# A change to a kernel

A Trainium2 kernel in Tile. Each change is traced through the code before it is run; then its result is given, and at the end why.

## The inputs

From the reference program:

~~~python
D_MODEL = 1024
BATCH = 1
SEQ = 512
DEPTH = 2
HEAD_DIM = 64
N_SB_HEADS = 4
N_MOBA_HEADS = 4
N_MLA_HEADS = 4
N_NSA_HEADS = 4
N_MEM_HEADS = 4
MEM_LEN = 256
BRANCH_W = 4 * HEAD_DIM
N_BRANCHES = 5
Q_BLOCK = 128
MOBA_BLOCK = 256
MOBA_TOPK = 3
MLA_Q_RANK = 256
MLA_KV_RANK = 128
MLA_NOPE = 64
MLA_ROPE = 32
MLA_V = 64
ROPE_THETA = 10000.0
NSA_CMP_LEN = 32
NSA_CMP_STRIDE = 16
NSA_SEL_LEN = 64
NSA_TOPN = 16
NSA_WINDOW = 512
NSA_PHI_HIDDEN = 128
N_GROUPS = 4
EXPERTS_PER_GROUP = 4
N_EXPERTS = N_GROUPS * EXPERTS_PER_GROUP
D_EXPERT = 256
TOPK_IN_GROUP = 2
DEEPNORM_ALPHA = (2.0 * DEPTH) ** 0.25
DEEPNORM_BETA = (8.0 * DEPTH) ** -0.25
LN_EPS = 1e-5
RMS_EPS = 1e-6
NEG = -1e30
BIG = 1e30
IN_TOTAL = sum(IN_SIZES)
IN_SPLITS = tuple(int(c) for c in np.cumsum(IN_SIZES)[:-1])
kernel_name = 'hybrid_gated_sparse_mixers_hmoe'
~~~

The reference program's inputs, by name, type and shape:

~~~text
x: float32 [1, 512, 1024]
mem: float32 [1, 256, 1024]
w_in: float32 [2, 1024, 2860]
g_cq: float32 [2, 256]
g_ckv: float32 [2, 128]
w_uq: float32 [2, 256, 384]
w_ukv: float32 [2, 128, 512]
nsa_pe: float32 [2, 32, 64]
w_phi_k1: float32 [2, 2048, 128]
w_phi_k2: float32 [2, 128, 64]
w_phi_v1: float32 [2, 2048, 128]
w_phi_v2: float32 [2, 128, 64]
w_mem_kv: float32 [2, 1024, 512]
w_br: float32 [2, 5, 256, 1024]
w_gate: float32 [2, 5, 1024, 1024]
b_gate: float32 [2, 5, 1024]
w_out: float32 [2, 1024, 1024]
ln1_g: float32 [2, 1024]
ln1_b: float32 [2, 1024]
w_rg: float32 [2, 1024, 4]
b_rg: float32 [2, 4]
w_re: float32 [2, 4, 1024, 4]
b_re: float32 [2, 4, 4]
w_up: float32 [2, 16, 1024, 512]
w_down: float32 [2, 16, 256, 1024]
ln2_g: float32 [2, 1024]
ln2_b: float32 [2, 1024]
~~~

## The kernel

This version passes the check below. Parts that the changes do not touch are left out, as marked.

~~~python
import math
from contextlib import ExitStack
import numpy as np
import concourse.bass as bass
import concourse.tile as tile
from concourse import mybir
F32 = mybir.dt.float32
F32R = mybir.dt.float32r
BF16 = mybir.dt.bfloat16
I32 = mybir.dt.int32
U32 = mybir.dt.uint32
AF = mybir.ActivationFunctionType
ALU = mybir.AluOpType
AX = mybir.AxisListType
P = 128
D = 1024
S = 512
NT = 4
KT = 8
DEPTH = 2
# ... lines 21 to 26 left out
CAP = 112
NE = 16
DE = 256
SLOPES = [2.0 ** (-2.0 * (h + 1)) for h in range(4)]
def host_constants():
# ... lines 32 to 42 left out
    half = 16
# ... lines 44 to 60 left out
    c["iota"] = np.tile(np.arange(CAP, dtype=np.float32), (P, 1))
    return c
class Trunk:
    def __init__(self, tc, A, C, out, dbg=None, upto=None):
        self.tc, self.nc, self.A, self.C, self.out = tc, tc.nc, A, C, out
# ... lines 66 to 73 left out
    def sb(self, pool, shape, tag, dt=F32):
        return pool.tile(shape, dt, tag=tag, name=self.nm(tag))
    def ps(self, tag, shape=(P, 512)):
        return self.pp[tag].tile(list(shape), F32, tag=tag, name=self.nm(tag))
    def hi(self, out, in_, scale=None, eng="act"):
        nc = self.nc
        if eng == "act":
            if scale is None:
                nc.scalar.copy(out, in_)
            elif isinstance(scale, float):
                nc.scalar.activation(out, in_, AF.Copy, scale=scale)
            else:
                nc.scalar.activation(out, in_, AF.Copy, scale=scale)
        else:
            if scale is None:
                nc.vector.tensor_copy(out, in_)
            else:
                nc.vector.tensor_scalar(out, in_, scale, None, ALU.mult)
    def lo(self, out, in_, hi, scale=None, eng="dve"):
        nc = self.nc
        e = nc.vector if eng == "dve" else nc.gpsimd
        if scale is None:
            e.tensor_tensor(out, in_, hi.bitcast(F32), ALU.subtract)
        else:
            e.scalar_tensor_tensor(out, in_, scale, hi.bitcast(F32), ALU.mult, ALU.subtract)
    def mm(self, out, lhsT, rhs, start, stop):
        self.nc.tensor.matmul(out, lhsT, rhs, start=start, stop=stop)
# ... lines 101 to 104 left out
    def tr(self, out, in_, k=P):
        self.nc.tensor.transpose(out, in_, self.ident[:k, :k])
    def load_w(self, src, shape, tag="rw", pool=None):
        t = self.sb(pool or self.wp, [P, 1024 if tag == "rw" else 256], tag)
# ... lines 109 to 123 left out
        self.lo(l, raw, h, eng=eng)
# ... lines 125 to 127 left out
    def fm_tile(self, wh, wl, M=P, N=S, x=None, cut=1):
# ... lines 129 to 156 left out
        its = [(g, kk) for g in range(2) for kk in range(4)]
# ... lines 158 to 174 left out
    def k_pair(self, ps, n=S):
# ... lines 176 to 183 left out
    def v_split(self, ps, nh=4):
# ... lines 185 to 189 left out
    def score_block(self, i, L, passes, strip, slope=1.0, gate=None, causal=False):
# ... lines 191 to 199 left out
        st = self.sb(self.ap, [P, 4], "st")
# ... lines 201 to 215 left out
        t = self.ps("pt")
# ... lines 217 to 227 left out
        o = self.sb(self.gp, [P, 2, S], "oh", F32R)
# ... lines 229 to 233 left out
        return self.sb(self.gp, [P, S], "oo")
    def pt_tiles(self):
        h = self.sb(self.ap, [P, 13 * P], "pth", F32R)
        l = self.sb(self.ap, [P, 13 * P], "ptl", F32R)
        return h, l
    def causal_dst(self, pt, i, rev=False):
# ... lines 240 to 251 left out
    def causal_head(self, passes, vt, strip=0, slope=1.0):
        pt = self.pt_tiles()
# ... lines 254 to 257 left out
        pv = self.ps("pv")
# ... lines 259 to 263 left out
    def mem_kv(self, l):
        A = self.A
        self.mk, self.mv = [], []
        mt = [self.sb(self.ap, [P, 2, MEM], "qk", F32R) for _ in range(KT)]
        for t in range(2):
            raw = self.load_w(A["mem"][0, t * P : (t + 1) * P, :], (D,))
            for g in range(2):
                x = self.ps(("pt", "s")[t])
                for j in range(4):
                    k = 4 * g + j
                    self.tr(x[:, j * P : (j + 1) * P], raw[:, k * P : (k + 1) * P])
                for j in range(4):
                    h = mt[4 * g + j][:, 0, t * P : (t + 1) * P]
                    self.hi(h, x[:, j * P : (j + 1) * P])
                    self.lo(mt[4 * g + j][:, 1, t * P : (t + 1) * P], x[:, j * P : (j + 1) * P], h)
        yield
        x = [self._K([m[:, i] for m in mt]) for i in range(2)]
        w = A["w_mem_kv"][l]
        for _ in self.tm_chunk(w, 256, lambda t, ps: self.mv.append(self.v_split(ps)), x, 2):
            pass
        yield
        for j in range(2):
            h, lw = self.split_w(self.load_w(self.cols(w, j * P, P), (KT, P)))
            self.mk += self.k_pair(self.fm_tile(h, lw, N=MEM, x=x), MEM)
        yield
# ... lines 289 to 299 left out
    def mem_att(self, l, out):
        for pr in range(2):
            o32 = self.o_tile()
            out.append(o32)
            for hh in range(2):
                h = 2 * pr + hh
                q, k = self.mq[h], self.mk[h]
                pt = self.pt_tiles()
# ... lines 308 to 310 left out
                pv = self.ps("pv")
# ... lines 312 to 317 left out
    def sb_v(self, l, outer="k"):
        self.sv = []
        yield from self.tm_chunk(self.A["w_in"][l], 512, lambda t, ps: self.sv.append(self.v_split(ps)), outer=outer)
# ... lines 321 to 328 left out
        for _ in self.fm_chunk(w, 0, useq):
            pass
        yield
        for _ in self.fm_chunk(w, 256, usek):
            pass
        yield
    def sb_att(self, l, out):
        nc = self.nc
        for pr in range(2):
            o32 = self.o_tile()
            out.append(o32)
            for hh in range(2):
                h = 2 * pr + hh
                passes = self.std_passes(self.sq[h], self.sk[h])
                pt = self.pt_tiles()
# ... lines 344 to 358 left out
                pv = self.ps("pv")
# ... lines 360 to 371 left out
        for _ in self.fm_chunk(w, 768, useq):
            pass
        yield
        for _ in self.fm_chunk(w, 1024, usek):
            pass
        yield
        for _ in self.tm_chunk(w, 1280, lambda t, ps: self.bv.append(self.v_split(ps))):
            pass
        yield
    def moba_att(self, l, out):
        for pr in range(2):
            o32 = self.o_tile()
            out.append(o32)
            for hh in range(2):
                h = 2 * pr + hh
                q, k = self.bq[h], self.bk[h]
                pv = self.causal_head(self.std_passes(q, k), lambda j: self.bv[j][:, h, :], 0, SLOPES[h])
# ... lines 389 to 391 left out
    def mla_qkv(self, l):
# ... lines 393 to 418 left out
        u = self.sb(self.wp, [P, 2, 1024], "wh", F32R)
# ... lines 420 to 436 left out
        gp = self.ps("s")
# ... lines 438 to 452 left out
                cc[j] = self.sb(self.ap, [P, 2, S], "cp", F32R)
# ... lines 454 to 511 left out
    def mla_att(self, l, out):
        for pr in range(2):
            o32 = self.o_tile()
            out.append(o32)
            for hh in range(2):
# ... lines 517 to 522 left out
                pv = self.causal_head(passes, lambda j: self.lv[j][:, h, :], 1)
# ... lines 524 to 617 left out
        for _ in self.fm_chunk(w, 1952, useq):
            pass
        yield
    def nsa_att(self, l, out):
# ... lines 622 to 638 left out
        st = self.sb(self.ap, [P, 3, 16], "cst")
# ... lines 640 to 650 left out
        pc = self.sb(self.ap, [P, 2, S], "cp", F32R)
        self.to_pt(sc, 4, [pc[:, m, :].rearrange("p (b q) -> p b q", q=P) for m in range(2)])
        for pr in range(2):
            o32 = self.o_tile()
            out.append(o32)
            for hh in range(2):
# ... lines 657 to 659 left out
                for m in range(2):
                    pt = self.pt_tiles()
# ... lines 662 to 666 left out
                pv = self.ps("pv")
                self.mm(pv, self.vc[:, h, :], pc[:, 0, :], True, False)
                self.mm(pv, self.vc[:, h, :], pc[:, 1, :], False, False)
                for m in range(2):
                    self.causal_pv(pv, pts[m], lambda j, m=m: self.nv[j][:, m, :], False, m == 1)
                self.pv_out(pv, o32, self.H2[hh])
                yield
            self.dump(f"o_nsa{pr}_{l}", o32)
    def gates(self, l, b, o, first):
        nc, A = self.nc, self.A
        if first:
            self.mg = self.sb(self.base, [P, KT, S], "mg")
        os = [self.o_split(x) for x in o]
        for f in range(KT):
            bh, bl = self.split_w(self.load_w(A["w_br"][l, b][:, f * P : f * P + P].rearrange("(k p) f -> p k f", p=P), (2, P), "rb", self.gp), "bh", pool=self.gp)
            h, lw = self.split_w(self.load_w(self.cols(A["w_gate"][l, b], f * P, P), (KT, P)))
            gp = self.fm_tile(h, lw)
            t = self.sb(self.gp, [P, S], "gt")
            nc.scalar.activation(t, gp, AF.Tanh, bias=self.bgh[:, b * 8 + f : b * 8 + f + 1], scale=0.5)
            bp = self.ps("f")
            for k in range(2):
                self.mm3(bp, bh[:, k, :], bl[:, k, :], *os[k], k == 0, k == 1)
            m = self.mg[:, f, :]
            if first:
                nc.vector.scalar_tensor_tensor(m, t, 1.0, bp, ALU.add, ALU.mult)
            else:
                nc.vector.scalar_tensor_tensor(t, t, 1.0, bp, ALU.add, ALU.mult)
                i = nc.gpsimd.tensor_tensor(m, m, t, ALU.add)
                if l == 0 and b in (1, 2):
                    self.fill_rows(8 * b - 8 + f, i)
            yield
    def setup(self):
        nc, C = self.nc, self.C
        cp = self.cp
        def ld(name, shape, src=None, tag=None):
            t = cp.tile(shape, F32, tag=tag or name, name=tag or name)
            nc.sync.dma_start(t, C[name] if src is None else src)
            return t
        self.ident = ld("mats", [P, P], C["mats"][:, 0, :], "ident")
        self.zeros = cp.tile([P, 1], F32, tag="zeros", name="zeros")
        nc.vector.memset(self.zeros, 0.0)
        self.ones = cp.tile([P, 2], F32, tag="ones", name="ones")
        nc.vector.memset(self.ones, 1.0)
        self.mhalf = cp.tile([P, 16], F32, tag="mhalf", name="mhalf")
        nc.vector.memset(self.mhalf, -0.5)
        self.onesb = cp.tile([P, P], BF16, tag="onesb", name="onesb")
        nc.vector.memset(self.onesb, 1.0)
        self.trib = cp.tile([P, P], BF16, tag="trib", name="trib")
        self.gate = cp.tile([P, NT, 12], F32, tag="gate", name="gate")
        self.ld = ld
    def setup_rest(self):
        C, ld = self.C, self.ld
# ... lines 719 to 725 left out
        self.nc.sync.dma_start(tri, C["mats"][:, 1, :])
        self.nc.vector.tensor_copy(self.trib, tri)
    def layer_cols(self, l):
# ... lines 729 to 735 left out
        ps = self.ps("f")
        self.nc.tensor.transpose(ps[:, 0:59], r[0:59, :], self.ident[:59, :59])
        self.pcol = self.sb(self.rp, [P, 59], "pcol")
        nc.vector.tensor_copy(self.pcol, ps[:, :59])
        self.bgh = self.sb(self.rp, [P, 40], "bgh")
        nc.vector.tensor_scalar(self.bgh, ps[:, :40], 0.5, None, ALU.mult)
    def x_tile(self, src, t, tag="f"):
        for g in range(2):
            x = self.ps(tag)
            for j in range(4):
                self.tr(x[:, j * P : (j + 1) * P], src[:, (4 * g + j) * P : (4 * g + j + 1) * P])
            v = x.rearrange("p (k q) -> p k q", q=P)
            h = self.xh[:, 4 * g : 4 * g + 4, t * P : (t + 1) * P]
            self.hi(h, v)
            self.lo(self.xl[:, 4 * g : 4 * g + 4, t * P : (t + 1) * P], v, h)
    @staticmethod
    def weave(*parts):
        at = sorted(((j + 0.5 + 0.01 * i) / n, i) for i, (g, n) in enumerate(parts) for j in range(n))
        for _, i in at:
            next(parts[i][0], None)
        for g, _ in parts:
            for _ in g:
                pass
    def start(self, l):
        A = self.A
        if l == 0:
            self.new_x()
            xs = []
            for t in range(NT):
                xs.append(self.sb(self.ap, [P, D], ("pth", "ptl", "cp", "cp")[t]))
                self.nc.sync.dma_start(xs[t], A["x"][0, t * P : (t + 1) * P, :])
            for t in range(NT):
                self.x_tile(xs[t], t, ("f", "pv")[t % 2] if t < 0 else "f")
            kv, q = self.mem_kv(l), self.mem_q(l)
            next(q)
            next(kv)
            next(q)
            self.setup_rest()
            for _ in kv:
                pass
            self.layer_cols(l)
# ... lines 777 to 790 stand in the diff
        seq = [(4, self.mem_att, 4), (0, self.sb_att, 4), (1, self.moba_att, 4), (2, self.mla_att, 4), (3, self.nsa_att, 4)]
        nxt = [(self.sb_qkv, 2), (self.moba_qkv, 3), (self.mla_qkv, 8), (self.nsa_qkv, 4), None]
        outs = []
        for n, (b, att, na) in enumerate(seq):
            outs.append((b, []))
            parts = [(att(l, outs[n][1]), na)]
            if n > 0:
                parts.append((self.gates(l, *outs[n - 1], n == 1), 8))
            if nxt[n] is not None:
                parts.append((nxt[n][0](l), nxt[n][1]))
            self.weave(*parts)
        return outs[-1]
# ... lines 803 to 805 left out
    def fill_rows(self, n, after):
        with self.tc.issue_after(after.ins):
            self.nc.gpsimd.dma_start(self.xd[n * CAP : (n + 1) * CAP, :].rearrange("p (a c) -> p a c", c=S),
                                     self.rope[:CAP].unsqueeze(1).to_broadcast([CAP, 2, S]))
    def norm(self, st, eps=LN_EPS):
        nc = self.nc
        mv = self.sb(self.rp, [P, 4], "mv")
        nc.vector.bn_aggr(mv[:, 0:2], st)
        nc.vector.tensor_scalar(mv[:, 1:2], mv[:, 1:2], eps, None, ALU.add)
        nc.gpsimd.tensor_tensor(mv[:, 2:3], mv[:, 1:2], self.mhalf[:, 0:1], ALU.pow)
        nc.vector.tensor_scalar(mv[:, 0:1], mv[:, 0:1], -1.0, None, ALU.mult)
        nc.vector.tensor_tensor(mv[:, 3:4], mv[:, 0:1], mv[:, 2:3], ALU.mult)
        return mv[:, 0:1], mv[:, 2:3], mv[:, 3:4]
# ... lines 819 to 821 left out
    def ln_params(self, which, l, pool, tag):
        t = self.sb(pool, [P, 2, D], tag)
        for j, n in enumerate(("g", "b")):
            self.nc.scalar.dma_start(t[:, j, :], self.A[f"ln{which}_{n}"][l].unsqueeze(0).to_broadcast([P, D]))
        return t[:, 0, :], t[:, 1, :]
    def w_out(self, l, h_dram):
# ... lines 828 to 830 left out
        last = self.nwh + self.neh
        pieces = [(p, k) for p in range(2) for k in range(KT)]
        wt = {}
        def weights(n):
            while len(wt) < min(n, len(pieces)):
                p, k = pieces[len(wt)]
                tag, pool = self.hl_slot()
                h, lw = self.split_w(self.load_w(w[k * P : (k + 1) * P, :], (1, D)), tag, "pool" if (p, k) in self.wo_pool else "dve", pool)
# ... lines 839 to 842 left out
        for f in range(KT):
            self.hi(mh[:, f, :], mg[:, f, :], 0.5)
            self.lo(ml[:, f, :], mg[:, f, :], mh[:, f, :], 0.5)
        self.h1 = self.sb(self.base, [P, NT, D], "mg")
        self.route_start()
        with tc.tile_pool(name=f"hr{l}", bufs=1, reuse_waits="tile") as hrp:
            hrp = self.bufs(hrp)
            hrs, todo = {}, []
            def rows(t):
                hrs[t] = self.sb(hrp, [P, D], "hr")
                nc.scalar.dma_start(hrs[t], h_dram[t * P : (t + 1) * P, :])
            def tick(n=1):
                for x in list(todo):
                    x[0] -= n
                    while x[0] <= 0:
                        d = next(x[1], None)
# ... lines 859 to 862 left out
            for p in range(2):
                ts = (2 * p, 2 * p + 1)
                o = {(t, half): self.ps("pv" if t % 2 and half else "f") for t in ts for half in range(2)}
                def mul(t, half, k):
                    c = slice(512 * half, 512 * half + 512)
                    sl = slice(t * P, (t + 1) * P)
                    self.mm3(o[t, half], mh[:, k, sl], ml[:, k, sl], wt[p, k][0][:, c], wt[p, k][1][:, c], k == 0, k == KT - 1)
                    tick()
                for k in range(KT - last):
# ... lines 872 to 875 left out
                    if p == 0 and k == 0:
                        self.load_pieces(l, self.BUFS["rp"])
                        self.router_w(l, hrp)
                        gb = self.ln_params(1, l, hrp, "lnp")
                        rows(0)
                        rows(1)
                weights(8 * p + KT)
                for t in ts:
                    g = self.rows_done(t, [o[t, half] for half in range(2)], hrs[t], gb, hrp)
                    for half in range(2):
                        for k in range(KT - last, KT):
                            mul(t, half, k)
                            if p == 0 and t % 2 and half:
                                weights(8 + k - (KT - last))
                        if half == 0:
                            todo.append([next(g), g])
# ... lines 892 to 899 left out
    def rows_done(self, t, o, hr, gb, pool):
        nc = self.nc
        st = self.sb(self.rp, [P, 2, 6], "bst")
        lp = self.ps("pt")
        xT = []
        for half in range(2):
# ... lines 906 to 911 left out
        for half in range(2):
# ... lines 913 to 935 left out
    def router_w(self, l, pool):
# ... lines 937 to 941 left out
        rb = self.sb(pool, [P, 20], "h1T")
# ... lines 943 to 947 left out
        for k in range(KT):
            self.mm(o[:, :20], self.pcol[:, 51 + k : 52 + k].to_broadcast([P, P]), raw[:, k, :], k == 0, k == KT - 1)
        for k in range(KT):
            self.mm(o[:, 32:52], self.ones[:, 0:1].to_broadcast([P, P]), self.wr[:, k, :], k == 0, k == KT - 1)
        self.rb = self.sb(pool, [P, 2, 20], "rb")
        nc.vector.tensor_tensor(self.rb[:, 0, :], o[:, :20], rb, ALU.add)
        nc.vector.tensor_copy(self.rb[:, 1, :], o[:, 32:52])
    def logits_in(self, x, half, pool):
        xT = self.sb(pool, [P, 4, P], "h1T")
        ps = self.ps("s")
        for j in range(4):
            k = 4 * half + j
            self.tr(ps[:, j * P : (j + 1) * P], x[:, k * P : (k + 1) * P])
        self.nc.scalar.copy(xT, ps.rearrange("p (k q) -> p k q", q=P))
        return xT
    def logits(self, o, xT, half):
        for j in range(4):
            k = 4 * half + j
            self.mm(o[:, :20], xT[:, j, :], self.wr[:, k, :], k == 0, k == KT - 1)
    def route_start(self):
        rp = self.rp
        self.lg = self.sb(rp, [P, NT, 20], "lg")
        self.gm = self.sb(rp, [P, NT], "gm")
        self.ev = self.sb(rp, [P, NT, 2], "ev")
        self.M = self.sb(rp, [P, NT, 2, 16], "M")
        self.own = self.sb(rp, [P, NT, 16], "own")
        self.sidx = self.sb(rp, [P, NT, 2], "sidx", I32)
        self.cb = self.sb(rp, [P, NT + 1, 16], "cb", BF16)
        self.nc.vector.memset(self.cb[:, 0, :], 0.0)
        self.scat = []
    def first_max(self, v, mx):
        V = self.nc.vector
        k = self.sb(self.rp, [P, 5], "gk")
        V.tensor_reduce(mx, v, AX.X, ALU.max)
        V.scalar_tensor_tensor(k[:, 0:4], v, mx, self.prio[:, 12:], ALU.is_equal, ALU.mult)
        V.tensor_reduce(k[:, 4:5], k[:, 0:4], AX.X, ALU.max)
        return k
    def route(self, t, lg):
        rp, V = self.rp, self.nc.vector
        goh = self.sb(rp, [P, 4], "goh")
        k = self.first_max(lg[:, 0:4], self.gm[:, t : t + 1])
        V.tensor_scalar(goh, k[:, 0:4], k[:, 4:5], -3.0e38, ALU.not_equal, ALU.mult)
        el = self.sb(rp, [P, 16], "el")
        V.tensor_tensor(el.rearrange("p (g e) -> p g e", g=4), lg[:, 4:20].rearrange("p (g e) -> p g e", g=4),
                        goh.unsqueeze(2).to_broadcast([P, 4, 4]), ALU.add)
        M, v, z = self.M[:, t], self.sb(rp, [P, 2, 8], "v8"), self.sb(rp, [P, 2, 16], "z")
# ... lines 994 to 997 left out
        for c in range(2):
            V.tensor_scalar(M[:, c], z[:, 1], v[:, 1, c : c + 1], None, ALU.is_equal)
        V.tensor_copy(self.ev[:, t], v[:, 0, 0:2])
        mb = self.sb(rp, [P, 16], "mb", BF16)
        V.tensor_tensor(mb, M[:, 0], M[:, 1], ALU.add)
        V.tensor_tensor(self.cb[:, t + 1, :], self.cb[:, t, :], mb, ALU.add)
        return mb
    def places(self, t, mb):
        nc, rp = self.nc, self.rp
        V = nc.vector
        M = self.M[:, t]
        rk = self.ps("pt")
        self.mm(rk[:, :16], self.onesb, self.cb[:, t, :], True, False)
        self.mm(rk[:, :16], self.trib, mb, False, True)
        slot, tmp = self.sb(rp, [P, 16], "slot"), self.sb(rp, [P, 2, 16], "rtmp")
        rank = tmp[:, 0]
        V.tensor_scalar(slot, rk[:, :16], float(self.cap), 65536.0, ALU.is_ge, ALU.mult)
        V.tensor_tensor(rank, rk[:, :16], self.vec[:, 8:24], ALU.add)
        V.tensor_tensor(slot, slot, rank, ALU.add)
        V.scalar_tensor_tensor(self.own[:, t], mb, -65536.0, slot, ALU.mult, ALU.add)
        si = self.sb(rp, [P, 2], "si")
        V.tensor_tensor(tmp, M, slot.unsqueeze(1).to_broadcast([P, 2, 16]), ALU.mult)
        V.tensor_reduce(si, tmp, AX.X, ALU.add)
        self.routed = V.tensor_copy(self.sidx[:, t, :], si)
        for c in range(2):
            i = nc.gpsimd.indirect_dma_start(
                out=self.xd[:, :], out_offset=bass.IndirectOffsetOnAxis(ap=self.sidx[:, t, c : c + 1], axis=0),
                in_=self.h1[:, t, :], in_offset=None, bounds_check=NE * CAP - 1, oob_is_err=False)
            for o in self.scat:
                self.tc.declare_no_dep(i.ins, o.ins, reason="rows of other tokens")
            self.scat.append(i)
    def route_rest(self):
        nc, rp = self.nc, self.rp
        V = nc.vector
        tot = self.ps("pt")
        self.mm(tot[:, :16], self.onesb, self.cb[:, NT, :], True, True)
        cnt = self.sb(rp, [P, 2], "cnt")
        V.tensor_reduce(cnt[:, 0:1], tot[:, :16], AX.X, ALU.max)
        self.cnt = self.sb(rp, [P, 1], "cnti", I32)
        V.tensor_copy(self.cnt, cnt[:, 0:1])
        tmp = self.sb(self.ep, [P, NT, 2, 16], "rbig")
        tm2 = self.sb(self.ep, [P, NT, 2, 16], "rbig")
        w = self.sb(rp, [P, 8, NT, 2], "rw")
        V.tensor_tensor(tmp, self.M, self.own.unsqueeze(2).to_broadcast([P, NT, 2, 16]), ALU.mult)
        V.tensor_reduce(w[:, 0], tmp, AX.X, ALU.add)
        V.tensor_tensor(tm2, self.M.rearrange("p t c e -> p (t c) e"), self.vec[:, 8:24].unsqueeze(1).to_broadcast([P, NT * 2, 16]), ALU.mult)
        V.tensor_reduce(w[:, 1], tm2, AX.X, ALU.add)
        V.tensor_scalar(w[:, 3], w[:, 0], 0.0, None, ALU.is_ge)
        V.tensor_scalar(w[:, 2], w[:, 0], 0.0, 65536.0, ALU.min, ALU.add)
# ... lines 1047 to 1052 stand in the diff
        nc.scalar.activation(eg, eg, AF.Exp)
        V.tensor_reduce(w[:, 4, :, 0], eg, AX.X, ALU.add)
        e = w[:, 5]
        V.tensor_tensor(e, self.ev, self.ev[:, :, 0:1].to_broadcast([P, NT, 2]), ALU.subtract)
        nc.scalar.activation(e, e, AF.Exp)
        V.tensor_reduce(w[:, 4, :, 1], e, AX.X, ALU.add)
        V.tensor_tensor(w[:, 6, :, 0], w[:, 4, :, 0], w[:, 4, :, 1], ALU.mult)
        V.reciprocal(w[:, 6, :, 0], w[:, 6, :, 0])
        V.tensor_tensor(e, e, w[:, 6, :, 0:1].to_broadcast([P, NT, 2]), ALU.mult)
        wo = w[:, 7]
        self.wc = self.sb(rp, [P, NT, 2], "wc")
# ... lines 1064 to 1075 stand in the diff
        return t
    def past_capacity(self, l):
        nc, A = self.nc, self.A
        for t in range(NT):
            h1T = self.yb[:, 3, :].rearrange("p (k q) -> p k q", k=KT)
            w1 = self.yb[:, 1, :]
            for g in range(2):
                ps = self.ps("f")
                for j in range(4):
                    self.tr(ps[:, j * P : (j + 1) * P], self.h1[:, t, (4 * g + j) * P : (4 * g + j + 1) * P])
                nc.scalar.copy(h1T[:, 4 * g : 4 * g + 4, :], ps.rearrange("p (k q) -> p k q", q=P))
            for e in range(NE):
                up = self.ps("f")
                for j in range(4):
                    w = w1.rearrange("p (k f) -> p k f", k=2)
# ... lines 1091 to 1101 stand in the diff
                    nc.sync.dma_start(w1, A["w_down"][l, e, P * j : P * j + P, :])
                    for half in range(2):
                        self.mm(y[half], hT[:, j * P : (j + 1) * P], w1[:, 512 * half : 512 * half + 512], j == 0, j == 1)
                for half in range(2):
                    c = slice(512 * half, 512 * half + 512)
                    nc.vector.scalar_tensor_tensor(self.h1[:, t, c], y[half], self.ow[:, t, e : e + 1], self.h1[:, t, c], ALU.mult, ALU.add)
    def load_pieces(self, l, n):
# ... lines 1109 to 1115 stand in the diff
                nc.sync.dma_start(v, A["w_up"][l, e, 256 * j : 256 * j + 256, :].rearrange("(k p) f -> p k f", p=P))
            else:
                v = t.rearrange("p (k f) -> p k f", k=1)
                nc.sync.dma_start(v, A["w_down"][l, e, P * (j - 4) : P * (j - 3), :].rearrange("(k p) f -> p k f", p=P))
            self.pieces.append(v)
    def hl_slot(self):
        self.nhi += 1
        return ("wh", self.wp) if (self.nhi - 1) % (self.nwh + self.neh) < self.nwh else ("eh", self.pre)
    def expert_split(self, n):
        if n not in self.hl:
            tag, pool = self.hl_slot()
            self.hl[n] = self.split_w(self.pieces[n], tag, "pool" if (n % 6 in self.pool_lo if n >= self.npre else n in self.pre_pool) else "dve", pool)
        return self.hl.pop(n) if n not in range(self.npre) else self.hl[n]
    def own_rows(self, e, ts):
        if 0 in ts:
            self.xp[e] = [self.ps(("s", "f")[e]) for _ in range(2)]
        for t in ts:
            one = self.one[:, e, t]
            self.nc.vector.tensor_scalar(one, self.iota, self.own[:, t, e : e + 1], 65536.0 - CAP * e, ALU.subtract, ALU.is_equal)
            for g in range(2):
                for j in range(4):
                    k = 4 * g + j
                    self.nc.tensor.matmul(self.xp[e][g][:, j * CAP : (j + 1) * CAP], self.h1[:, t, k * P : (k + 1) * P], one,
                                          start=t == 0 and j == 0, stop=t == NT - 1, skip_group_check=True)
    def rows_in(self, e, q):
        return q.dma_start(self.yb[:CAP, 2 + e % 2, :], self.xd[e * CAP : (e + 1) * CAP, :])
    def expert_x(self, e):
        xh, xl = self.xT[:, e % 2, 0], self.xT[:, e % 2, 1]
        for g in range(2):
            if e in self.xp:
                x = self.xp[e][g]
            else:
                x = self.ps("s")
                for j in range(4):
                    k = 4 * g + j
                    self.tr(x[:, j * CAP : (j + 1) * CAP], self.yb[:CAP, 2 + e % 2, k * P : (k + 1) * P], CAP)
            v = x[:, : 4 * CAP].rearrange("p (k q) -> p k q", q=CAP)
            self.hi(xh[:, 4 * g : 4 * g + 4, :], v)
            self.lo(xl[:, 4 * g : 4 * g + 4, :], v, xh[:, 4 * g : 4 * g + 4, :])
    def expert_up(self, l, e, j):
        if j == 0:
            self.up[e] = self.ps("f")
        xh, xl = self.xT[:, e % 2, 0], self.xT[:, e % 2, 1]
        self.load_pieces(l, 6 * e + j + 1)
        h, lw = self.expert_split(6 * e + j)
        up = self.up[e][:CAP]
        for kk in range(2):
            k = 2 * j + kk
            self.mm(up, xh[:, k, :], h[:, kk, :], k == 0, False)
            self.mm(up, xh[:, k, :], lw[:, kk, :], False, False)
            self.mm(up, xl[:, k, :], h[:, kk, :], False, k == KT - 1)
    def expert_down(self, l, e, j, hT, y):
        self.load_pieces(l, 6 * e + 5 + j)
        h, lw = self.expert_split(6 * e + 4 + j)
        js = slice(j * CAP, (j + 1) * CAP)
        for half in range(2):
            c = slice(512 * half, 512 * half + 512)
            self.mm(y[half], hT[:, 0, js], h[:, 0, c], j == 0, False)
            self.mm(y[half], hT[:, 0, js], lw[:, 0, c], False, False)
            self.mm(y[half], hT[:, 1, js], h[:, 0, c], False, j == 1)
    def experts(self, l):
        nc = self.nc
        self.up = {}
        self.rows_in(3, nc.sync)
        for j in range(4):
            self.expert_up(l, 0, j)
# ... lines 1182 to 1233 stand in the diff
            for half, tag in enumerate(("mt", "mt") if n == "g" else ("mt", "krh")):
                t = self.sb(self.ap, [P, 512], tag)
                nc.scalar.dma_start(t, self.A[f"ln2_{n}"][l, 512 * half : 512 * half + 512].unsqueeze(0).to_broadcast([P, 512]))
                gb.append(t)
        last = l == DEPTH - 1
# ... lines 1239 to 1261 stand in the diff
                for j in range(2):
# ... lines 1263 to 1287 stand in the diff
            self.w_out(l, self.A["x"][0] if l == 0 else self.hd)
            with tc.tile_pool(name=f"exp{l}", bufs=1, reuse_waits="tile") as ep:
                self.ep = self.bufs(ep)
                self.slots += [(self.ep, "re")] * nre
                self.load_pieces(l, nrp + self.nrw + self.nfirst)
                i = self.rows_in(2, nc.sync)
                with tc.issue_after(i.ins):
                    self.load_pieces(l, len(self.slots))
                self.hl = {}
                with tc.issue_after(self.routed.ins):
                    self.route_rest()
# ... lines 1299 to 1313 stand in the diff
    pool_lo = (2,)
    qs = "pp"
    class _Pool:
        def __init__(self, pool, bufs):
            self.pool, self.bufs = pool, bufs
        def tile(self, shape, dt, tag, name):
            return self.pool.tile(shape, dt, tag=tag, name=name, bufs=self.bufs.get(tag, 1))
    def bufs(self, pool):
        return self._Pool(pool, self.BUFS)
    def run(self):
        tc, nc = self.tc, self.nc
        self.cap = getattr(self, "cap", CAP)
        with ExitStack() as ctx:
            self.cp = ctx.enter_context(tc.tile_pool(name="const", bufs=1))
            self.wp = self._Pool(ctx.enter_context(tc.tile_pool(name="wts", bufs=1)), dict(rw=self.nrw, wh=self.nwh))
            self.rp = self.bufs(ctx.enter_context(tc.tile_pool(name="route", bufs=1)))
            self.base = self._Pool(ctx.enter_context(tc.tile_pool(name="base", bufs=1)), {})
            dp = ctx.enter_context(tc.tile_pool(name="rows", bufs=1, space=bass.MemoryType.DRAM))
            self.xd = dp.tile([NE * CAP, D], F32, tag="xd", name="xd")
            self.yd = dp.tile([NE * CAP, D], F32, tag="yd", name="yd")
            self.hd = dp.tile([S, D], F32, tag="hd", name="hd")
            self.pp = {}
            for tag, n in (("f", 3), ("s", 2), ("pt", 2), ("pv", 1)):
                self.pp[tag] = ctx.enter_context(tc.tile_pool(name=f"ps_{tag}", bufs=n, space=bass.MemoryType.PSUM))
# ... lines 1338 to 1351 stand in the diff
def kernel(**inputs):
    import numpy as _np
    import concourse.bacc as _bacc
    import concourse.tile as _tile
    from concourse import mybir as _mybir
    from concourse.bass_utils import run_bass_kernel_spmd as _run
    nc = _bacc.Bacc("TRN2", target_bir_lowering=False, num_devices=1)
    arrays, A, C = {}, {}, {}
    for name in _INS:
        a = _np.ascontiguousarray(inputs[name])
        arrays[f"in_{name}_dram"] = a
        A[name] = nc.dram_tensor(f"in_{name}_dram", a.shape, _mybir.dt.from_np(a.dtype), kind="ExternalInput").ap()
    for name, a in host_constants().items():
        arrays[f"const_{name}_dram"] = a
        C[name] = nc.dram_tensor(f"const_{name}_dram", a.shape, _mybir.dt.from_np(a.dtype), kind="ExternalInput").ap()
    out = nc.dram_tensor("out_0_dram", (1, S, D), _mybir.dt.float32, kind="ExternalOutput").ap()
    with _tile.TileContext(nc) as tc:
        Trunk(tc, A, C, out).run()
    r = _run(nc, [arrays], core_ids=[0])
    return r.results[0]["out_0_dram"]
~~~

## The check

Each version is built for the chip and then run in the instruction-level simulator with its race detector on. The run must end, and the outputs must be finite and agree with the reference within bounds. A version can fail by a data race, a semaphore race, a deadlock, NaN or inf, wrong values, a read of memory that it has not written, or a refusal by the build. The simulator fills memory that was never written with NaN and refuses most reads of bytes that still belong to an earlier tile. Tile gives a tile its slot at its first write; tiles of one tag take their slots in the order in which the code first writes them, while other ready work may be reordered; a deadlock over slots is found when the kernel is built.

## Change 1, to the kernel above

~~~diff
--- before.py
+++ after.py
@@ -777,14 +777,12 @@
             for _ in self.sb_v(l):
                 pass
         else:
-            for _ in self.mem_kv(l):
-                pass
-            v = self.sb_v(l, "t")
-            for t, _ in enumerate(self.combine(l - 1, [(self.ap, x) for x in ("pth", "ptl", "cp", "cp")] + [(self.gp, "oh")] * 2)):
-                if t >= self.lag:
-                    next(v)
-            for _ in v:
-                pass
+            g = dict(m=self.mem_kv(l), v=self.sb_v(l, "t"), **dict(zip("0123", self.combine(l - 1))))
+            for c in self.order:
+                next(g[c])
+            for c in "mv":
+                for _ in g[c]:
+                    pass
             for _ in self.mem_q(l, 2):
                 pass
     def mixer(self, l):
@@ -1047,6 +1045,7 @@
         V.tensor_scalar(w[:, 1], w[:, 1], float(self.cap - 1), None, ALU.add)
         V.tensor_tensor(w[:, 2], w[:, 2], w[:, 1], ALU.min)
         self.gidx = self.sb(rp, [P, NT, 2], "gidx", I32)
+        V.tensor_scalar(w[:, 2], w[:, 2], float((NE - 1) * CAP - 1), None, ALU.min)
         V.tensor_copy(self.gidx, w[:, 2])
         eg = self.sb(rp, [P, NT, 4], "eg")
         V.tensor_tensor(eg, self.lg[:, :, 0:4], self.gm.unsqueeze(2).to_broadcast([P, NT, 4]), ALU.subtract)
@@ -1064,12 +1063,16 @@
         V.tensor_scalar(e, e, 1.0 / ALPHA, None, ALU.mult)
         V.tensor_tensor(wo, e, w[:, 3], ALU.mult)
         V.tensor_tensor(self.wc, e, wo, ALU.subtract)
+        V.tensor_tensor(w[:, 1], self.wc, self.M[:, :, :, NE - 1], ALU.mult)
+        V.tensor_tensor(self.wc, self.wc, w[:, 1], ALU.subtract)
+        self.we = self.sb(rp, [P, NT], "we")
+        V.tensor_reduce(self.we, w[:, 1], AX.X, ALU.add)
         V.tensor_tensor(tmp, self.M, wo.unsqueeze(3).to_broadcast([P, NT, 2, 16]), ALU.mult)
         self.ow = self.sb(rp, [P, NT, 16], "ow")
         V.tensor_tensor(self.ow, tmp[:, :, 0], tmp[:, :, 1], ALU.add)
-    def swiglu(self, ps, pool, n=P):
+    def swiglu(self, ps, pool, tag, n=P):
         nc = self.nc
-        t = self.sb(pool, [P, DE], "sw")[:n]
+        t = self.sb(pool, [P, DE], tag)[:n]
         nc.scalar.activation(t, ps[:n, :DE], AF.Tanh, scale=0.5)
         nc.vector.scalar_tensor_tensor(t, t, 1.0, ps[:n, :DE], ALU.add, ALU.mult)
         nc.vector.tensor_tensor(t, t, ps[:n, DE : 2 * DE], ALU.mult)
@@ -1091,11 +1094,11 @@
                     nc.sync.dma_start(w, A["w_up"][l, e, 256 * j : 256 * j + 256, :].rearrange("(k p) f -> p k f", p=P))
                     for k in range(2):
                         self.mm(up, h1T[:, 2 * j + k, :], w[:, k, :], j + k == 0, j + k == 4)
-                hh = self.swiglu(up, self.ep)
+                hh = self.swiglu(up, self.gp, "gt")
                 tp = self.ps("pv")
                 for j in range(2):
                     self.tr(tp[:, j * P : (j + 1) * P], hh[:, j * P : (j + 1) * P])
-                hT = self.sb(self.ep, [P, DE], "hTf")
+                hT = self.sb(self.gp, [P, DE], "oo")
                 nc.vector.tensor_scalar(hT, tp[:, :DE], 0.5, None, ALU.mult)
                 y = [self.ps("pt"), self.ps("pt")]
                 for j in range(2):
@@ -1109,7 +1112,11 @@
         nc, A = self.nc, self.A
         while len(self.pieces) < min(n, 6 * NE):
             e, j = divmod(len(self.pieces), 6)
-            pool, tag = self.slots[len(self.pieces) % len(self.slots)]
+            pool, tag = self.slots[self.slot % len(self.slots)]
+            self.slot += 1
+            while tag == "re" and len(self.pieces) >= self.re_end:
+                pool, tag = self.slots[self.slot % len(self.slots)]
+                self.slot += 1
             t = self.sb(pool, [P, 1024], tag)
             if j < 4:
                 v = t.rearrange("p (k f) -> p k f", k=2)
@@ -1182,52 +1189,80 @@
             if j == 1:
                 self.own_rows(1, range(NT))
                 self.expert_x(1)
-        for e in range(NE):
-            more = e + 1 < NE
-            hh = self.swiglu(self.up[e], self.ep, CAP)
-            if more:
-                self.expert_up(l, e + 1, 0)
-                self.expert_up(l, e + 1, 1)
-            tp = self.ps("pv")
-            for j in range(2):
-                self.tr(tp[:, j * CAP : (j + 1) * CAP], hh[:, j * P : (j + 1) * P], CAP)
-            hT = self.sb(self.ep, [P, 2, 2 * CAP], "hT", F32R)
-            self.hi(hT[:, 0, :], tp[:, : 2 * CAP], 0.5)
-            self.lo(hT[:, 1, :], tp[:, : 2 * CAP], hT[:, 0, :], 0.5)
-            if e + 2 < NE:
-                self.expert_x(e + 2)
-                if e + 4 < NE:
-                    self.rows_in(e + 4, self.xq)
-            y = [self.ps("pt")[:CAP], self.ps("pt")[:CAP]]
-            for j in range(2):
-                self.expert_down(l, e, j, hT, y)
-            yo = self.yb[:CAP, e % 2, :]
-            rows = slice(e * CAP, (e + 1) * CAP)
+        for e in range(NE - 1):
+            self.expert_step(l, e)
+    def expert_step(self, l, e):
+        nc = self.nc
+        more = e + 1 < NE
+        hh = self.swiglu(self.up[e], *((self.ep, "sw") if more else (self.gp, "gt")), CAP)
+        if more:
+            self.expert_up(l, e + 1, 0)
+        tp = self.ps("pv")
+        for j in range(2):
+            self.tr(tp[:, j * CAP : (j + 1) * CAP], hh[:, j * P : (j + 1) * P], CAP)
+        hT = self.sb(self.ep, [P, 2, 2 * CAP], "hT", F32R) if more else self.sb(self.gp, [P, 2, 2 * CAP], "bh", F32R)
+        self.hi(hT[:, 0, :], tp[:, : 2 * CAP], 0.5)
+        self.lo(hT[:, 1, :], tp[:, : 2 * CAP], hT[:, 0, :], 0.5)
+        if more:
+            self.expert_up(l, e + 1, 1)
+        if e + 2 < NE:
+            self.expert_x(e + 2)
+            if e + 4 < NE:
+                self.rows_in(e + 4, self.xq)
+        y = [self.ps("pt")[:CAP], self.ps("pt")[:CAP]]
+        for j in range(2):
+            self.expert_down(l, e, j, hT, y)
+        yo = self.yb[:, e % 2, :] if more else self.sb(self.gp, [P, D], "oh")
+        for half in range(2):
+            c = slice(512 * half, 512 * half + 512)
+            if more or half == 0:
+                nc.scalar.copy(yo[:CAP, c], y[half])
+            else:
+                nc.vector.tensor_copy(yo[:CAP, c], y[half])
+        if more:
+            self.yq.dma_start(self.yd[e * CAP : (e + 1) * CAP, :], yo[:CAP])
+            for j in (2, 3):
+                self.expert_up(l, e + 1, j)
+        else:
+            self.y = yo
+    def last_expert(self, l):
+        nc = self.nc
+        n = nc.values_load(self.cnt[0:1, 0:1], min_val=0, max_val=S)
+        with self.tc.If(n > self.cap):
+            self.past_capacity(l)
+        e = NE - 1
+        one = self.sb(self.pre, [P, D], "rp")
+        iota, one = one[:, NT * CAP : (NT + 1) * CAP], one[:, : NT * CAP]
+        nc.sync.dma_start(iota, self.C["iota"])
+        for t in range(NT):
+            o = one[:, t * CAP : (t + 1) * CAP]
+            nc.vector.tensor_scalar(o, iota, self.own[:, t, e : e + 1], 65536.0 - CAP * e, ALU.subtract, ALU.is_equal)
+            nc.vector.tensor_scalar(o, o, self.we[:, t : t + 1], None, ALU.mult)
+        ys = []
+        for t in range(NT):
+            ys.append([self.sb(self.pre, [P, D], "rp") for _ in range(2)])
+            for c in range(2):
+                nc.gpsimd.indirect_dma_start(
+                    out=ys[t][c], out_offset=None, in_=self.yd[:, :],
+                    in_offset=bass.IndirectOffsetOnAxis(ap=self.gidx[:, t, c : c + 1], axis=0),
+                    bounds_check=e * CAP - 1, oob_is_err=False)
+        self.expert_step(l, e)
+        ps = self.ps("s")
+        for t in range(NT):
+            self.tr(ps[:CAP, t * P : (t + 1) * P], one[:, t * CAP : (t + 1) * CAP])
+        self.oneT = self.sb(self.gp, [P, S], "oo")
+        nc.scalar.copy(self.oneT[:CAP], ps[:CAP])
+        for t in range(NT):
             for half in range(2):
                 c = slice(512 * half, 512 * half + 512)
-                if more or half == 0:
-                    nc.scalar.copy(yo[:, c], y[half])
+                x, y = self.h1[:, t, c], [y[:, c] for y in ys[t]]
+                if t in self.cmb_pool:
+                    nc.scalar.activation(y[0], y[0], AF.Copy, scale=self.wc[:, t, 0:1])
+                    nc.gpsimd.tensor_tensor(x, x, y[0], ALU.add)
                 else:
-                    nc.vector.tensor_copy(yo[:, c], y[half])
-                if not more:
-                    nc.sync.dma_start(self.yd[rows, c], yo[:, c])
-            if more:
-                self.yq.dma_start(self.yd[rows, :], yo)
-            if more:
-                for j in (2, 3):
-                    self.expert_up(l, e + 1, j)
-    def gather(self, t, at):
-        ys = []
-        for c in range(2):
-            pool, tag = at[(2 * t + c) % len(at)]
-            y = self.sb(pool, [P, D], tag)
-            self.nc.gpsimd.indirect_dma_start(
-                out=y, out_offset=None, in_=self.yd[:, :],
-                in_offset=bass.IndirectOffsetOnAxis(ap=self.gidx[:, t, c : c + 1], axis=0),
-                bounds_check=NE * CAP - 1, oob_is_err=False)
-            ys.append(y)
-        return ys
-    def combine(self, l, at):
+                    nc.vector.scalar_tensor_tensor(x, y[0], self.wc[:, t, 0:1], x, ALU.mult, ALU.add)
+                nc.vector.scalar_tensor_tensor(x, y[1], self.wc[:, t, 1:2], x, ALU.mult, ALU.add)
+    def combine(self, l):
         nc = self.nc
         gb = []
         for n in ("g", "b"):
@@ -1239,23 +1274,15 @@
         if not last:
             self.new_x()
             self.layer_cols(l + 1)
-        ahead = len(at) // 2
-        ys = [self.gather(t, at) for t in range(ahead)]
-        for t in range(NT):
+        def parts(t):
             h = self.h1[:, t, :]
             st = self.sb(self.rp, [P, 2, 6], "bst")
             halves = [h[:, 512 * i : 512 * i + 512] for i in range(2)]
             for i, x in enumerate(halves):
-                y = [y[:, 512 * i : 512 * i + 512] for y in ys[t]]
-                if t in self.cmb_pool:
-                    nc.scalar.activation(y[0], y[0], AF.Copy, scale=self.wc[:, t, 0:1])
-                    nc.gpsimd.tensor_tensor(x, x, y[0], ALU.add)
-                else:
-                    nc.vector.scalar_tensor_tensor(x, y[0], self.wc[:, t, 0:1], x, ALU.mult, ALU.add)
-                nc.vector.scalar_tensor_tensor(x, y[1], self.wc[:, t, 1:2], x, ALU.mult, ALU.add)
+                o = self.ps("pt")
+                self.mm(o, self.oneT[:CAP, t * P : (t + 1) * P], self.y[:CAP, 512 * i : 512 * i + 512], True, True)
+                nc.vector.tensor_tensor(x, x, o, ALU.add)
                 nc.vector.bn_stats(st[:, i, :], x)
-            if t + ahead < NT:
-                ys.append(self.gather(t + ahead, at))
             _, r, shift = self.norm(st, LN_EPS / ALPHA ** 2)
             for i, x in enumerate(halves):
                 nc.scalar.activation(x, x, AF.Identity, bias=shift, scale=r)
@@ -1263,25 +1290,30 @@
                     (nc.gpsimd if (i, j) in self.cmb_gb else nc.vector).tensor_tensor(x, x, gb[2 * j + i], (ALU.mult, ALU.add)[j])
                 if last:
                     nc.sync.dma_start(self.out[0, t * P : (t + 1) * P, 512 * i : 512 * i + 512], x)
+            yield
             if not last:
                 nc.sync.dma_start(self.hd[t * P : (t + 1) * P, :], h)
                 if "h2" in self.dbg:
                     nc.sync.dma_start(self.dbg["h2"][t * P : (t + 1) * P, :], h)
                 self.x_tile(h, t, "s")
             yield
-    def layer(self, l):
+        return [parts(t) for t in range(NT)]
+    def open_gat(self, n):
+        st = ExitStack()
+        self.gp = self.bufs(st.enter_context(self.tc.tile_pool(name=f"gat{n}", bufs=1, reuse_waits="tile", side="right")))
+        return st
+    def layer(self, l, gat):
         nc, tc = self.nc, self.tc
-        with tc.tile_pool(name=f"gat{l}", bufs=1, reuse_waits="tile", side="right") as gp:
-            self.gp = self.bufs(gp)
-            with tc.tile_pool(name=f"att{l}", bufs=1, reuse_waits="tile") as ap:
-                self.ap = self.bufs(ap)
-                self.start(l)
-                last = self.mixer(l)
-            for _ in self.gates(l, *last, False):
-                pass
+        with tc.tile_pool(name=f"att{l}", bufs=1, reuse_waits="tile") as ap:
+            self.ap = self.bufs(ap)
+            self.start(l)
+            last = self.mixer(l)
+        for _ in self.gates(l, *last, False):
+            pass
+        gat.close()
         with tc.tile_pool(name=f"pre{l}", bufs=1, reuse_waits="tile") as pre:
             pre = self.bufs(pre)
-            self.nhi, self.pieces = 0, []
+            self.nhi, self.slot, self.pieces = 0, 0, []
             nrp, nre = self.BUFS["rp"], self.BUFS["re"]
             self.pre = pre
             self.slots = [(pre, "rp")] * nrp + [(self.wp, "rw")] * self.nrw
@@ -1299,15 +1331,16 @@
                     for j in range(self.npre):
                         self.expert_split(j)
                 self.experts(l)
-                n = nc.values_load(self.cnt[0:1, 0:1], min_val=0, max_val=S)
-                with tc.If(n > self.cap):
-                    self.past_capacity(l)
+            gat = self.open_gat(l + 1)
+            self.last_expert(l)
+        return gat
     BUFS = dict(rb=2, bh=2, gt=2, oo=4, oh=2, qk=14, v=6, ne=3, st=6, ot=2, mt=3, cp=2, uw=3,
                 wo=5, hr=3, h1T=2, mv=2, s1=2, bst=2, sw=2, hT=2, rp=18, re=4, eh=2, rtmp=2, rbig=2, y=8)
     nrw, nwh = 3, 3
     nfirst, npre = 0, 5
     pre_pool = ()
-    gap, lag = (3, 2, 8), 1
+    re_end = 94
+    gap, order = (3, 2, 8), "m01mm021v3v2v3v"
     cmb_pool, cmb_gb = (2, 3), ((1, 1),)
     wo_pool = ((1, 1), (1, 3), (1, 5))
     neh = BUFS["eh"]
@@ -1338,14 +1371,16 @@
             self.xq = {'s': nc.sync, 'a': nc.scalar, 'p': nc.gpsimd}[self.qs[0]]
             self.yq = {'s': nc.sync, 'a': nc.scalar, 'p': nc.gpsimd}[self.qs[1]]
             self.setup()
+            gat = self.open_gat(0)
             for l in range(DEPTH):
-                self.layer(l)
+                gat = self.layer(l, gat)
                 if self.upto == f"l{l}":
                     break
             with tc.tile_pool(name="tail", bufs=1, reuse_waits="tile") as ap:
                 self.ap = self.bufs(ap)
-                for _ in self.combine(l, [(self.ap, "y")] * 8):
-                    pass
+                for c in self.combine(l):
+                    next(c)
+            gat.close()
 _INS = ["x", "mem", "w_in", "g_cq", "g_ckv", "w_uq", "w_ukv", "nsa_pe", "w_phi_k1", "w_phi_k2", "w_phi_v1", "w_phi_v2",
         "w_mem_kv", "w_br", "w_gate", "b_gate", "w_out", "ln1_g", "ln1_b", "w_rg", "b_rg", "w_re", "b_re", "w_up", "w_down",
         "ln2_g", "ln2_b"]
~~~

### Trace

1. Hunks in the diff's order.
- `start`: layer 1 steps four `combine` generators, `mem_kv` and `sb_v` by `order`.
- `route_rest`: `gidx` is clamped to 1679; expert 15's weight moves from `wc` to a new `we`.
- `swiglu`, `past_capacity`: scratch moves from `ep` to `gp` tags "gt" and "oo".
- `load_pieces`: a new `slot` counter skips "re" from piece 94.
- `experts`, `expert_step`, `last_expert`: expert 15 runs after pool `exp` closes; the gathers go to eight "rp" tiles, `one` to a ninth; new `oneT` ("oo"), `y` ("oh"), `hT` ("bh").
- `combine`: one matmul per half into "pt"; per-tile generators.
- `layer`, `open_gat`, `run`: `gat{l+1}` opens before `last_expert(l)` and closes after the next layer's gates.
- Constants `re_end`, `order`.

2. Do the generators get the right number of steps? "m01mm021v3v2v3v" holds m three times, each digit twice and v four times. `mem_kv` has three `yield`s and `parts` two. `x_tile` runs at the second step of each digit: tile 0 at position 5, tile 1 at 7, tile 2 at 11, tile 3 at 13. The v steps stand at 8, 10, 12 and 14, so they need tiles 0, 1, 2, 3 in turn if one step takes one tile, and each is written earlier. The body of `tm_chunk` is left out. In the tail one `next(c)` reaches both output DMAs, since `last` is true.

3. Do the gathers read written rows? `yd` rows 0 to 1679 are written by experts 0 to 14 through `yq`; rows 1680 to 1791 are no longer written. The clamp `(NE - 1) * CAP - 1` is 1679 and `bounds_check=e * CAP - 1` is 1679 as well. A token of expert 15 reads row 1679 with `wc` set to zero by the subtraction of `w[:, 1]`. Every gathered row is therefore written, and each `ys` tile is filled on all 128 partitions.

4. Is expert 15's share right? `w[:, 1]` becomes `wc * M[..., 15]`, shape [P, 4, 2], after its last use in the `min`; `we` sums over c. `one` is `(iota - own) == 65536 - 1680`. With `own` = 1680 + rank − 65536 this holds at iota = rank, the form of `own_rows`. A token past capacity has `own` ≥ 0 and no match. After the transposes `oneT[:112, t*128...]` is [rank, token], and the matmul with `y[:112]` gives `we * y[rank]` on 128 partitions, 512 columns, one bank. Both operands are F32 in SBUF. `iota` takes columns 448 to 560 of a 1024-column tile and is written by the DMA before its reads. The arithmetic matches the former gather.

5. Does a tile of the closed pool `exp` get used in `last_expert`? The indentation places `gat = self.open_gat(l + 1)` and `self.last_expert(l)` outside `with ... as ep`. `expert_step(l, 15)` has `more` false, so it takes `hh` from "gt", `hT` from "bh", `yo` from "oh", and calls no `expert_x` or `rows_in`. `up[15]` is PSUM. Pieces 94 and 95 are loaded by `load_pieces(l, 95)` and `(l, 96)` inside `expert_down`, because step 14 ends at `6*15+3+1` = 94 pieces; the skip keeps them off "re". `expert_split` uses `wp` or `pre`. `own`, `we`, `gidx`, `wc`, `cnt` come from `rp`. What remains is `past_capacity`: `h1T = self.yb[:, 3, :]` and `w1 = self.yb[:, 1, :]`. The line that allocates `yb` is left out, between `self.slots = ...` and `self.w_out`. `self.rows_in(2, nc.sync)` uses `yb` with no allocation printed inside the `ep` block, and `route_rest`, printed with its hunks, holds none. So `yb` is allocated before `exp` opens and does not belong to it.

6. Do the "rp" slots suffice? Slots number 18 + 3 + 4 = 25: indices 0 to 17 "rp", 18 to 20 "rw", 21 to 24 "re". Piece 93 has index 18 ("rw"), piece 94 index 19, piece 95 index 20, all "rw". Pieces 75 to 92 took "rp" and are split by step 14. The nine new "rp" tiles fit into 18 slots, and each waits only on splits that precede it. No cycle forms here.

7. What is live across the `If`? In the passing code the `If` came after all experts, with no PSUM tile open. Now `up[15]` holds one of three "f" slots from step 14 until `swiglu` in `expert_step(l, 15)`, which follows the `If`. Inside it `past_capacity` allocates `ps = self.ps("f")` twice per t and `up = self.ps("f")` sixteen times per t, 72 tiles in all. Each is released by its own reader inside the block before the next but one is needed: `ps` by the ScalarE copy, `up` by `swiglu`. The question is whether a tile must take the slot of the tile three before it. In allocation order up[15], ps g0, ps g1, up e0, the fourth tile would then wait for up[15], whose reader stands behind the block, a cycle. Slots are given at the first write from the free ones, so two free slots serve a chain in which at most two tiles are live. The passing code also keeps `xp[1]` (two "f" tiles) beside `up[0]`, which fills three slots without settling this point. On the printed lines the block needs two slots and has two.

8. Other PSUM tags. "pt" (2): both `y` tiles of step 14 are released by their copies; inside the `If` a pair per expert fits; in `combine` one `o` per half is freed by the add at once, beside `mem_kv`'s single "pt" tile. "pv" (1): `tp` is freed by `hi` and `lo`. "s": `ps` is freed by the copy into `oneT`. Four transposes share that bank without accumulation, which the Trainium skill (PSUM — Partial Sum Buffer) gives as safe.

9. Do `y` and `oneT` block the next layer? "oh" has 2 slots and "oo" 4; both tiles are released by the eighth `combine` matmul, at position 9 of `order`, before `mixer` calls `o_tile` or `o_split`. "oh" was already used at [P, D] and [P, 2, S], 4096 bytes. The "bh" tiles of `gates` take 2×256×4 = 2048 bytes and the new one 2×224×4 = 1792 bytes, so "bh" does not grow.

10. Space and pool order. `gat` now lives beside `pre` but only after `exp` closes, and stands on the right side while `pre`, `att` and `tail` close on the left; `gat.close()` runs once per pool. `gat` holds about 2 + 4 + 4 + 8 + 8 KiB; `exp` frees 16 KiB of "re" plus "sw", "hT", "rbig" and whatever unprinted lines add. In the last `gat` "rb" is unused and `tail` loses its eight "y" tiles. The total cannot be formed from the printed lines.

11. Order on `h1`. The `If` adds to `h1`, then the gather terms, then the matmul term, then `bn_stats`; all are tile accesses under Tile's dependencies, and `new_x` and `layer_cols` still come first in `combine`. The removed DMAs to `yd[rows, c]` carried no wait that a remaining read needs, by step 3.

12. No fault follows from the printed lines. The riskiest places are the open `up[15]` across the `If`, closed by three "f" slots against a need of two, and the gather of unwritten `yd` rows, closed by the clamp to `(NE - 1) * CAP - 1`. A slot deadlock at the `If` ranks first among the residual risks, lack of SBUF space second. The forecast is a pass.

Verdict before the run: it passes the check (chance of passing: 60 in 100).

### Result

The version deadlocked.

~~~text
DeadlockException: Deadlock detected!
Tile f_1483_7679 (needed by I-7678, BassTileConditionalBlock from kernel.py::1231) is waiting for a slot of tag 'f' of pool 'ps_f' (bufs=3); only 1 of that tag's slots is held (by f_1466_7582), but this control-flow block can't start until as many are free as its body uses.
Tile s_1919_9958 (needed by I-9959, InstMatmult from kernel.py::106) is waiting for a slot of tag 's' of pool 'ps_s' (bufs=2); all of that tag's slots are held by s_1894_9854, s_1918_9945.
Tile rb_2135_11164 (needed by I-11165, InstDMACopy from kernel.py::116) is waiting for a slot of tag 'rb' of pool 'gat1' (bufs=2); all of that tag's slots are held by rb_2090_10921, rb_2128_11119.
Tile rw_1935_10078 (needed by I-10079, InstDMACopy from kernel.py::116) is waiting for a slot of tag 'rw' of pool 'wts' (bufs=3); all of that tag's slots are held by rw_1914_9915, rw_1917_9943, rw_1931_10043.
Tile wh_1932_10045 (needed by I-10046, InstTensorCopy from kernel.py::82) is waiting for a slot of tag 'wh' of pool 'wts' (bufs=3); all of that tag's slots are held by wh_1890_9831, wh_1892_9842, wh_1930_10016.
If the tiles on a line above must be live at the same time, raise bufs= for their tag or give some of them another tag.
  line 1403, in kernel: with _tile.TileContext(nc) as tc:
~~~

## Trying a fix

The message says that the conditional block of I-7678 needs tile f_1483_7679 and cannot start until as many "f" slots are free as its body uses; one of three is held, by f_1466_7582. That holder is `up[15]`, filled during step 14. Its reader, `swiglu`, is in `expert_step(l, e)`, which `last_expert` places after the `If`. Step 7 counted two simultaneously live tiles, but a block needs its slots free at entry, and `past_capacity` writes 72 "f" tiles. The `s`, `rb`, `rw` and `wh` lines concern later instructions and likely follow from the stalled block. One repair is to let `up[15]` be read before the block. Moving the block directly after expert 15 does so without retagging PSUM, and still precedes `oneT`, which shares "oo" with the body.

~~~diff
--- before.py
+++ after.py
@@ -1228,7 +1228,4 @@
     def last_expert(self, l):
         nc = self.nc
-        n = nc.values_load(self.cnt[0:1, 0:1], min_val=0, max_val=S)
-        with self.tc.If(n > self.cap):
-            self.past_capacity(l)
         e = NE - 1
         one = self.sb(self.pre, [P, D], "rp")
@@ -1248,4 +1245,7 @@
                     bounds_check=e * CAP - 1, oob_is_err=False)
         self.expert_step(l, e)
+        n = nc.values_load(self.cnt[0:1, 0:1], min_val=0, max_val=S)
+        with self.tc.If(n > self.cap):
+            self.past_capacity(l)
         ps = self.ps("s")
         for t in range(NT):
~~~

Expert 15 now frees its "f", "gt", "pv" and "pt" tiles before the block; `self.y` is in "oh" and the gathers are in "rp", neither allocated by the body. `oneT` comes later in "oo", so its first write stays behind. The additions to `h1` keep their order. The risk left is a fault that the deadlock hid: SBUF space, or a race among the new generators or gathers. A pass is the more likely outcome. Chance of passing: 80 in 100.

The patched version passed the check.

The run confirms that the block builds once `up[15]` is read first, and the patched version passed the simulator check, though it was not run on a chip. The patch cures the fault for the check. It gives up only the block's place ahead of expert 15 and the gathers; the late expert, the fused combine and the gathers into "rp" all stay. The printed code shows no second place to mend.

## Why change 1 failed

Before the change the `If` followed the whole `experts` loop, so every `up[e]` had been read and no "f" tile was held at the block's entry. In change 1 the reader of `up[15]` could not be moved ahead of the block: `swiglu` writes a tile of "gt", and tiles of one tag are first written in code order, in which the body's "gt" tiles came first. The deadlock is found at build.

On a chip. The build stops while the instructions are being ordered, so no program exists and nothing reaches a chip.

The trace in hindsight. Step 7 found the place, the open `up[15]` across the `If`, and closed it wrongly: "two free slots serve a chain in which at most two tiles are live". It left out that the block can't start until as many slots are free as its body uses, however few of its tiles are live at once.

The printed code gave the warning: the body's 72 "f" tiles against `("f", 3)`, a reader of `up[15]` behind the block, and a former `If` that stood where no "f" tile was held. Step 7 noted these facts and admitted that the passing code did not settle the point.

Step 12 repeated "three "f" slots against a need of two" and should have forecast the deadlock. Step 5 is wrong that the skip keeps pieces 94 and 95 off "re": by step 6 they fall on "rw" without it. Step 5 also misplaces the allocation of `yb`: the line numbers leave no room between `self.slots = ...` (1287) and `self.w_out` (1288). Its conclusion that `yb` precedes `exp` stands, because the printed lines between the opening of `exp` and `rows_in(2, nc.sync)` allocate no `yb`. Step 8 counts a single "pt" tile in `mem_kv`, whose loop over `g` writes two. None of these bears on the deadlock. The SBUF space risk from step 10 did not stop the patched version.

To carry over. When a `tc.If` block or the code around it is moved, list for each tag that its body allocates the tiles written before the block whose last use cannot come before it. If the ones among these tiles that the body does not use and the slots that it uses exceed `bufs` together, the build deadlocks. A body that writes at least `bufs` tiles of a tag may use all of its slots, as here, and then one such held tile is enough.
